# A change to a kernel

A Trainium2 kernel in raw Bass. Each change is traced through the code before it is run; then its result is given, and at the end why.

## The inputs

From the reference program:

~~~python
D_MODEL = 2048
BATCH = 1
SEQ = 256
DEPTH = 1
POOL_WINDOWS = (2, 4, 8, 16)
POOL_GROUPS = 4
POOL_WIDTH = D_MODEL // 2
POOL_GROUP_DIM = POOL_WIDTH // POOL_GROUPS
GLA_HEADS = 4
GLA_KEY_DIM = D_MODEL // 2
GLA_VALUE_DIM = D_MODEL
GLA_HEAD_K = GLA_KEY_DIM // GLA_HEADS
GLA_HEAD_V = GLA_VALUE_DIM // GLA_HEADS
GLA_GATE_RANK = 16
GLA_GATE_TAU = 16.0
GLA_CHUNK = 64
D_FF = -(-8 * D_MODEL // (3 * 256)) * 256
N_BRANCHES = 2
EPS = 1e-6
IN_SIZES = (POOL_WIDTH, GLA_KEY_DIM, GLA_KEY_DIM, GLA_VALUE_DIM, GLA_GATE_RANK, GLA_VALUE_DIM, N_BRANCHES * D_MODEL)
D_IN = sum(IN_SIZES)
DEPTH_2 = 2
MEM_TOKENS = 256
ROPE_THETA = 10000.0
Q_BLOCK = 128
MLA_HEADS = D_MODEL // 256
QK_NOPE_DIM = 128
QK_ROPE_DIM = 64
QK_HEAD_DIM = QK_NOPE_DIM + QK_ROPE_DIM
V_HEAD_DIM = 128
Q_LORA_RANK = D_MODEL // 4
KV_LORA_RANK = D_MODEL // 8
MLA_WIDTH = MLA_HEADS * V_HEAD_DIM
CONV_WIDTH = D_MODEL // 4
CONV_K = 3
MEM_HEADS = 4
MEM_HEAD_DIM = D_MODEL // 16
def setup_inputs(seed=0):
    out = dict(first_inputs(seed))
    for name, value in second_inputs(seed + 1).items():
        if name != "x":
            out[name + "_2"] = value
    return out
def setup_inputs(seed=0):
    import zlib
    import numpy as np
    out = dict(_drawn_inputs(seed))
    spreads = {}
    factors = {'b_branch_gates': 8.0,
     'q_norm_g_2': 8.0,
     'kv_norm_g_2': 8.0,
     'mem_norm_g_2': 8.0,
     'post_norm_g_2': 3.627}
    for name, (base, spread) in spreads.items():
        noise = np.random.default_rng([zlib.crc32(name.encode()), seed]).standard_normal(out[name].shape)
        drawn = base * np.exp(spread * noise) if base else spread * noise
        out[name] = __import__('jax').numpy.asarray(drawn.astype(out[name].dtype))
    for name, factor in factors.items():
        out[name] = (out[name] * factor).astype(out[name].dtype)
    return out
~~~

## The kernel

This version passes the check below. Parts that the changes do not touch are left out, as marked.

~~~python
from contextlib import ExitStack
import numpy as np
import concourse.bass as bass
from concourse import mybir
F32 = mybir.dt.float32
F32R = mybir.dt.float32r
I32 = mybir.dt.int32
ACT = mybir.ActivationFunctionType
ALU = mybir.AluOpType
AX = mybir.AxisListType
T = 256
DM = 2048
KD = DM // 128
# ... lines 14 to 22 stand in the diff
for _n, _w in (("mix_pre", 16), ("ffn_pre", 16), ("pre0", 16), ("pre1", 16), ("mem0", 16), ("mem1", 16),
               ("q0", 4), ("q1", 4), ("kv0", 2), ("kv1", 2), ("gla", 4), ("pool", 8), ("conv0", 12), ("conv1", 12)):
    GAINS[_n] = (_at, _w)
    _at += _w
G_END = _at
def shape_constants():
    c = np.zeros((128, C_END), np.float32)
    c[:, C_ID:C_ID + 128] = np.eye(128, dtype=np.float32)
    for l, m in enumerate(LEVELS):
# ... lines 32 to 44 stand in the diff
    for g, w in enumerate((2, 4, 8, 16)):
        for t in range(256):
            lo = max(t + 1 - w, 0)
            pm[lo:t + 1, g, t] = 1.0 / (t + 1 - lo)
            pm[t, g, t] -= 1.0
    pool = pm.astype(np.float32).reshape(2, 128, 1024).transpose(1, 0, 2).reshape(128, 2048)
    return c, np.ascontiguousarray(pool)
class Queues:
    def __init__(self, nc, ctx):
        self.nc, self.ctx = nc, ctx
        self.engines = {"sync": nc.sync, "gpsimd": nc.gpsimd, "scalar": nc.scalar, "vector": nc.vector,
                        "tensor": nc.tensor}
# ... lines 57 to 63 left out
    def put(self, engine, stage, fn, waits, by=1):
        sem = self.sem(stage)
        need = {}
        for w in waits:
            if w is not None:
                need[w[0]] = max(need.get(w[0], 0), w[1])
        for name, value in need.items():
            if self.waited[engine].get(name, 0) < value:
# ... lines 72 to 76 left out
    def pe(self, fn, *waits, stage="pe_bg"):
        return self.put("tensor", stage, fn, waits)
    def dve(self, fn, *waits, stage="dve_bg"):
        return self.put("vector", stage, fn, waits)
    def act(self, fn, *waits, stage="act_bg"):
        return self.put("scalar", stage, fn, waits)
    def pool(self, fn, *waits, stage="pool"):
        return self.put("gpsimd", stage, fn, waits)
    def dma(self, stage, out, in_, *waits):
        return self.put("sync", stage, lambda e: e.dma_start(out, in_), waits, by=16)
class Halves:
    def __init__(self, h, l):
        self.h, self.l, self.ready, self.read = h, l, {}, None
# ... lines 90 to 92 left out
        self.n = sum(w for _, w in cols)
        self.renews = ()
def turns(n):
    for _ in range(n):
        yield
def build(nc, a, cst, cpool, gains, out):
    with ExitStack() as ctx:
        q = Queues(nc, ctx)
        base = 1152
        def at(name, shape, off, dt=F32):
            return nc.alloc_sbuf_tensor_at(name, shape, dt, offset=base + int(off * 1024))
        ident = at("ident", [128, 128], 0)
# ... lines 105 to 113 stand in the diff
        RA, RB, RC = 68, 100, 132
        def halves(name, nk, off_h, off_l):
            return Halves(at(name + "h", [128, nk, T], off_h, F32R), at(name + "l", [128, nk, T], off_l, F32R))
        pm = [ctx.enter_context(nc.psum_tensor(f"pm{i}", [128, 2, 512], F32)) for i in range(2)]
        pb = {i: ctx.enter_context(nc.psum_tensor(f"pb{i}", [128, 512], F32)) for i in (4, 5, 6, 7)}
        pm_free = [(), ()]
        bank_free = {4: (), 5: (), 6: (), 7: ()}
        busy = set()
        done = {}
        def acquire(*banks):
            for b in banks:
                if b not in busy:
                    busy.add(b)
                    return b
            return None
        def release(b, *tokens):
            bank_free[b] = tokens
            busy.discard(b)
# ... lines 132 to 136 left out
        def spawn(g):
            gens.append(g)
# ... lines 139 to 144 left out
        def until(cond):
            n = 0
            while not cond():
                assert gens and n < 20000, "nothing left to wait for"
# ... lines 149 to 153 left out
        t_c = [q.dma("d_c0", ident[:, :], cst[:, C_ID:C_ID + 128])]
        def split(ps_view, dst, kt0, n, gname, gi, toks):
            if gname is None:
                h = q.act(lambda e: e.activation(dst.h[:, kt0:kt0 + n, :], ps_view, ACT.Copy), *toks, stage="act_h")
                return q.dve(lambda e: e.tensor_tensor(dst.l[:, kt0:kt0 + n, :], ps_view,
                                                       dst.h[:, kt0:kt0 + n, :].bitcast(F32), ALU.subtract),
                             h, stage="dve_l")
            for j in range(n):
                h = q.act(lambda e, j=j: e.activation(dst.h[:, kt0 + j, :], ps_view[:, j, :], ACT.Copy,
                                                      scale=gcol(gname, gi + j)), *toks, t_gain, stage="act_h")
            for j in range(n):
                l = q.dve(lambda e, j=j: e.scalar_tensor_tensor(
                    dst.l[:, kt0 + j, :], ps_view[:, j, :], gcol(gname, gi + j),
                    dst.h[:, kt0 + j, :].bitcast(F32), ALU.mult, ALU.subtract), h, t_gain, stage="dve_l")
            return l
        def transposes(src, toks, nft, dst, kt0, gname=None, gi=0, free=(), after=None, lead=2):
            pending = None
            yield from turns(lead)
            def evacuate(p):
                b, i, n, t = p
                view = pb[b][:, 0:n * T].rearrange("p (n t) -> p n t", t=T)
                l = split(view, dst, kt0 + i, n, gname, gi + i, (t, *free))
                release(b, l)
                for j in range(n):
                    dst.ready[kt0 + i + j] = l
            for i in range(0, nft, 2):
                n = min(2, nft - i)
                while (b := acquire(6, 7)) is None:
                    if pending:
                        evacuate(pending)
                        pending = None
                    yield
                def run(e, i=i, n=n, b=b):
                    for j in range(n):
                        for half in range(2):
                            o = j * T + half * 128
                            ins = e.transpose(pb[b][:, o:o + 128], src(i + j, half), ident[:, :])
                    return ins
                t = q.pe(run, t_c[0], *bank_free[b], *toks(i), *(toks(i + 1) if n == 2 else ()), stage="pe_t")
                if pending:
                    evacuate(pending)
                pending = (b, i, n, t)
                if after is not None:
                    after(t)
                yield
            evacuate(pending)
        def copy_transposed(src, toks, nft, dst, put, free=(), after=None):
            yield from turns(2)
            for i in range(0, nft, 2):
                n = min(2, nft - i)
                while (b := acquire(6, 7)) is None:
                    yield
                def run(e, i=i, n=n, b=b):
                    for j in range(n):
                        for half in range(2):
                            o = j * T + half * 128
                            ins = e.transpose(pb[b][:, o:o + 128], src(i + j, half), ident[:, :])
                    return ins
                t = q.pe(run, t_c[0], *bank_free[b], *toks, stage="pe_t")
                yield
                view = pb[b][:, 0:n * T].rearrange("p (n t) -> p n t", t=T)
                c = q.act(lambda e, i=i, n=n, view=view: e.activation(dst(i, n), view, ACT.Copy), t, *free)
                release(b, c)
# ... lines 217 to 219 left out
        def rstd(parts, n, toks, into):
            width = parts[1]
            s = parts[0]
            if n > 1:
                r = stat(2)
                t = q.dve(lambda e: e.tensor_reduce(r, s.rearrange("p (h c) -> p h c", h=2), AX.X, ALU.add), *toks)
# ... lines 226 to 229 left out
            t = q.dve(lambda e: e.tensor_scalar(v, s2, 1.0 / width, EPS, ALU.mult, ALU.add), *toks)
            return q.pool(lambda e: e.tensor_tensor(into, v, neg_half, ALU.pow), t, t_nh)
        junk_t = [None]
        def squares(src, ssout, *toks):
            n = 1
            for d in src.shape[1:]:
                n *= d
            junk_t[0] = q.act(lambda e: e.activation(junk[:, 0:n], src, ACT.Square, accum_out=ssout),
                              *toks, junk_t[0])
            return junk_t[0]
# ... lines 240 to 242 left out
        def load(j):
# ... lines 244 to 247 left out
            for ap, w in g.cols:
                loads[j] = q.dma(f"d_w{j % NRAW}", r[:, :, o:o + w],
                                 ap[kts[0] * 128:(kts[-1] + 1) * 128, :].rearrange("(k p) n -> p k n", p=128), free)
                o += w
        def emit_split(j):
# ... lines 253 to 256 left out
            if g.gain is None:
                th = q.act(lambda e: e.activation(h[:, 0:n], r[:, 0:n], ACT.Copy), loads[j], free, stage="act_w")
                tl = q.dve(lambda e: e.tensor_tensor(l[:, 0:n], r[:, 0:n], h[:, 0:n].bitcast(F32), ALU.subtract),
                           th, stage="dve_w")
            else:
                for i, k in enumerate(kts):
                    s = slice(i * g.n, (i + 1) * g.n)
                    th = q.act(lambda e, s=s, k=k: e.activation(h[:, s], r[:, s], ACT.Copy, scale=gcol(g.gain, k)),
                               loads[j], free, t_gain, stage="act_w")
                for i, k in enumerate(kts):
                    s = slice(i * g.n, (i + 1) * g.n)
                    tl = q.dve(lambda e, s=s, k=k: e.scalar_tensor_tensor(
                        l[:, s], r[:, s], gcol(g.gain, k), h[:, s].bitcast(F32), ALU.mult, ALU.subtract),
                        th, t_gain, stage="dve_w")
            split_done.append(tl)
            if j + NRAW < len(slabs):
                load(j + NRAW)
        def stream(groups):
            for g in groups:
                for i in range(0, len(g.kts), g.per):
                    slabs.append((g, g.kts[i:i + g.per]))
# ... lines 278 to 284 left out
            for g in groups:
                until(lambda: pm_free[pair] is not None)
                acc, free = pm[pair], pm_free[pair]
                pm_free[pair] = None
                first, last = g.kts[0], g.kts[-1]
                for i in range(0, len(g.kts), g.per):
# ... lines 291 to 294 left out
                    for m, k in enumerate(kts):
                        until(lambda: k in g.act.ready)
                        def run(e, k=k, m=m, h=h, l=l):
                            s = slice(m * g.n, (m + 1) * g.n)
                            for half in range(2):
                                t = slice(half * 128, half * 128 + 128)
# ... lines 301 to 303 left out
                                ins = e.matmul(o, g.act.l[:, k, t], h[:, s], start=False, stop=(k == last))
                            return ins
                        tok = q.pe(run, split_done[n], g.act.ready[k], *free, stage="pe_w")
                        free = ()
                        pump()
                    pe_done.append(tok)
                    n += 1
                g.act.read = tok
                for act in g.renews:
                    act.ready.clear()
# ... lines 314 to 324 left out
        t_x = [q.dma(f"d_xc{c}", X0[:, :, c * 512:(c + 1) * 512], x_in[:, :, c * 512:(c + 1) * 512]) for c in range(4)]
        t_gain = q.dma("d_g", gain[:, :], gains)
        neg_half = stat(2)
        t_nh = q.pool(lambda e: e.memset(neg_half, -0.5))
# ... lines 329 to 331 left out
        def start():
# ... lines 333 to 335 left out
            for i, _ in enumerate(g):
                if i < 8:
                    half, c = i // 4, i % 4
                    toks.append(squares(X0[:, half, c * 512:(c + 1) * 512], ss1[:, half * 4 + c:half * 4 + c + 1], t_x[c]))
# ... lines 340 to 345 left out
        p_tm = at("p_tm", [128, 2, 1024], RB)
        dT = at("dT", [128, 8, T], RB + 16)
        poolM = at("poolM", [128, 2, 4, T], RC + 16)
        wpool = at("wpool", [128, 8, T], RC + 24)
        paT = halves("paT", 8, RC + 32, RC + 40)
        def fin_p(c):
            def fin(acc, tok, free_now):
# ... lines 353 to 355 left out
                for half in range(2):
                    t = q.act(lambda e, half=half: e.activation(
                        p_tm[:, half, c * 512:(c + 1) * 512], acc[:, half, :], ACT.Copy, scale=rs1[:, half:half + 1]),
                        tok, done["rs1"])
                free_now(t)
                yield from turns(2)
                for i in range(2):
                    ft0 = 4 * c + 2 * i
                    while (b := acquire(4, 5)) is None:
                        yield
                    def run(e, ft0=ft0, b=b):
                        for j in range(2):
                            for h in range(2):
                                ins = e.matmul(pb[b][:, j * T:(j + 1) * T], p_tm[:, h, (ft0 + j) * 128:(ft0 + j + 1) * 128],
                                               poolM[:, h, ft0 // 2, :], start=(h == 0), stop=(h == 1))
                        return ins
                    t1 = q.pe(run, t, done["pm"], *bank_free[b])
                    yield
                    t2 = q.dve(lambda e, ft0=ft0, b=b: e.tensor_copy(
                        dT[:, ft0:ft0 + 2, :], pb[b][:, :].rearrange("p (n t) -> p n t", t=T)), t1)
                    def run2(e, ft0=ft0, b=b):
                        for j in range(2):
                            for h in range(2):
                                ins = e.matmul(pb[b][:, j * T:(j + 1) * T], wpool[:, ft0 + h, j * 128:(j + 1) * 128],
                                               dT[:, ft0 + h, :], start=(h == 0), stop=(h == 1))
                        return ins
                    yield from turns(2)
                    t3 = q.pe(run2, t2, done["wp"])
                    yield
                    l = split(pb[b][:, :].rearrange("p (n t) -> p n t", t=T), paT, ft0, 2, "pool", ft0, (t3,))
                    release(b, l)
                    paT.ready[ft0] = paT.ready[ft0 + 1] = l
                    done["pool_pe"] = t3
                    done["pool_dve"] = l
# ... lines 390 to 395 stand in the diff
        glrT = at("glrT", [32, T], 218.5)
        def constants():
            done["pm"] = q.dma("d_pm", poolM[:, :, :, :].rearrange("p a g t -> p (a g t)"), cpool)
            yield from turns(4)
            done["wp"] = q.dma("d_wp", wpool[:, :, :], a["w_pool"][0].rearrange("g (c p) d -> p (g c) d", p=128))
            yield from turns(4)
# ... lines 402 to 410 stand in the diff
            while "rs1" not in done:
                yield
            for half in range(2):
                t = q.act(lambda e, half=half: e.activation(glr[:, half, :], acc[:, half, 0:16], ACT.Copy,
                                                            scale=rs1[:, half:half + 1]), tok, done["rs1"])
            free_now(t)
            yield from turns(2)
            while (b := acquire(6, 7)) is None:
                yield
            def run(e):
                for half in range(2):
                    ins = e.transpose(pb[b][0:16, half * 128:half * 128 + 128], glr[:, half, :], ident[:, :])
                return ins
            t = q.pe(run, t, t_c[0], *bank_free[b], stage="pe_t")
            yield
            t = q.dve(lambda e: e.tensor_copy(glrT[0:16, :], pb[b][0:16, 0:T]), t, t_one)
            release(b, t)
            yield from turns(2)
            tl = []
            for i in range(4):
                half, c = i // 2, i % 2
                while (b := acquire(4, 5)) is None:
                    yield
                t1 = q.pe(lambda e, half=half, c=c, b=b: e.matmul(
                    pb[b][:, :], glrT[0:17, half * 128:half * 128 + 128], wgu[:, c * 512:(c + 1) * 512],
                    start=True, stop=True), t, done["wgu"], *bank_free[b])
                yield
                lo = la[:, half, c * 512:(c + 1) * 512]
                t2 = q.dve(lambda e, lo=lo, b=b: e.tensor_scalar(lo, pb[b][:, :], 0.0, None, ALU.min), t1)
                tm = latmp[:, i, :]
                t3 = q.dve(lambda e, lo=lo, tm=tm, b=b: e.scalar_tensor_tensor(tm, lo, -2.0, pb[b][:, :],
                                                                               ALU.mult, ALU.add), t2)
                release(b, t3)
                yield
                t4 = q.act(lambda e, tm=tm: e.activation(tm, tm, ACT.Exp, scale=-1.0), t3)
                tl.append((lo, tm, t2, t4))
            yield
            ends = []
            for lo, tm, t2, t4 in tl:
# ... lines 450 to 458 stand in the diff
        oTp = [halves(f"oT{h}", 4, RC + 8 * h, RC + 8 * h + 4) for h in range(4)]
        class Heads:
            read = None
            ready = {}
            class part:
                def __init__(self, which):
                    self.which = which
                def __getitem__(self, i):
                    p, k, t = i
                    return (oTp[k // 4].h if self.which == "h" else oTp[k // 4].l)[p, k % 4, t]
            h, l = part("h"), part("l")
        oT = Heads()
        oT.ready = {}
        STG = [at(f"stg{i}", [128, 2, 512], 180 + 4 * i) for i in range(2)]
# ... lines 473 to 486 stand in the diff
                if ring4_free[i] is not None:
                    f = ring4_free[i]
                    ring4_free[i] = None
                    return i, f
            return None
        def fin_qk(h):
            def fin(acc, tok, free_now):
                while done["head"] < h - 2 or (s := take4()) is None:
                    yield
                i, f = s
                S = ring4[i]
                for half in range(2):
# ... lines 499 to 506 stand in the diff
                    hin[h, "q" if ft < 2 else "k"] = c
# ... lines 508 to 514 stand in the diff
                for half in range(2):
                    t = q.act(lambda e, half=half: e.activation(HV[h][:, half, :], acc[:, half, :], ACT.Copy,
                                                                scale=rs1[:, half:half + 1]), tok, done["rs1"],
                              done["x0T"], done["x0sq"], done["pool_pe"])
                free_now(t)
                hin[h, "v"] = t
                yield
                spawn(head(h))
            return fin
        rsil = {}
        def fin_r(h):
            def fin(acc, tok, free_now):
                while (s := take4()) is None:
                    yield
                i, f = s
                for half in range(2):
                    t = q.act(lambda e, half=half: e.activation(ring4[i][:, half, :], acc[:, half, :], ACT.Silu,
                                                                scale=rs1[:, half:half + 1]), tok, *f)
                free_now(t)
                rsil[h] = (i, t)
                yield
# ... lines 536 to 542 stand in the diff
            busy.update((4, 5))
# ... lines 544 to 681 stand in the diff
            if h == 3:
                done["gla_end"] = to
            oT_h = oTp[h]
            oT_h.ready = {}
            lastt = []
            yield from transposes(lambda ft, half: R[:, half, ft * 128:(ft + 1) * 128], lambda ft: on, 4, oT_h, 0,
                                  "gla", 0, free=(to,), after=lastt.append)
            ring4_free[ri] = (lastt[-1],)
            for k in range(4):
                oT.ready[h * 4 + k] = oT_h.ready[k]
            done["oT", h] = True
        mixT = halves("mixT", 16, RB, RB + 16)
# ... lines 694 to 698 left out
        def fin_gate(c, br):
            i = bi_n[0] % 2
            bi_n[0] += 1
            def fin(acc, tok, free_now):
                bt = q.dma(f"d_bi{i}", BI[i][:, :], b_br[br:br + 1, c * 512:(c + 1) * 512].broadcast_to([128, 512]),
                           bi_free[i])
                while (s := take4()) is None:
# ... lines 706 to 708 left out
                for half in range(2):
                    t = q.dve(lambda e, half=half: e.scalar_tensor_tensor(
                        G[:, half, :], acc[:, half, :], rs1[:, half:half + 1], BI[i][:, :], ALU.mult, ALU.add), tok, bt, *f)
# ... lines 712 to 718 left out
        def fin_branch(c, br):
            def fin(acc, tok, free_now):
# ... lines 721 to 724 left out
                t = q.dve(lambda e: e.tensor_tensor(G[:, :, :], acc[:, :, :], G[:, :, :], ALU.mult), tok, tg)
# ... lines 726 to 732 left out
                t = q.dve(lambda e: e.tensor_tensor(G0[:, :, :], G0[:, :, :], G[:, :, :], ALU.add), t, done["ga", c])
                ring4_free[r] = (t,)
                lastt = []
                yield
                yield from transposes(lambda ft, half: G0[:, half, ft * 128:(ft + 1) * 128], lambda ft: (t,), 4, mixT,
                                      4 * c, free=(done["gla_end"],), after=lastt.append)
                ring4_free[r0] = (lastt[-1],)
                done["mix", c] = lastt[-1]
            return fin
        X = at("X", [128, 2, DM], RC)
# ... lines 743 to 746 left out
        mkT = [at(f"mkT{l}", [128, 4, T], 200 + 8 * l) for l in range(2)]
        mv = [at(f"mv{l}", [128, 2, 512], 204 + 8 * l) for l in range(2)]
        x2T = halves("x2T", 16, RB, RB + 16)
        def fin_out(c, WOt, BCt, bct, ssq, tag, prior=()):
            def fin(acc, tok, free_now):
# ... lines 752 to 754 left out
                for half in range(2):
                    w.append(squares(acc[:, half, :], ssq[:, half * 4 + c:half * 4 + c + 1], tok))
                cs = slice(c * 512, (c + 1) * 512)
                for half in range(2):
                    t = q.dve(lambda e, half=half: e.tensor_tensor(WOt[:, half, cs], acc[:, half, :], BCt[:, cs], ALU.mult),
# ... lines 760 to 764 left out
        def residual(tag, WOt, Xt, ssq, xt, dstT, gname, sq_next, rs_next, free, out_dma=False):
            while any((tag, c) not in done for c in range(4)) or (tag == "wo1" and "X" not in done):
# ... lines 767 to 771 left out
            def add(c):
                cs = slice(c * 512, (c + 1) * 512)
                for half in range(2):
                    txs[c, half] = q.dve(lambda e, half=half: e.scalar_tensor_tensor(
                        Xt[:, half, cs], WOt[:, half, cs], r[:, half:half + 1], Xt[:, half, cs], ALU.mult, ALU.add),
                        tr, done[tag, c][0], xt())
            if out_dma:
                o = out.rearrange("b (h p) d -> p (b h) d", p=128)
                for c in range(4):
                    add(c)
                    for half in range(2):
                        done["out"] = q.dma("d_out", o[:, half, c * 512:(c + 1) * 512],
# ... lines 784 to 786 left out
            add(0)
            for c in range(4):
                if c < 3:
                    add(c + 1)
                yield from transposes(lambda ft, half: Xt[:, half, (4 * c + ft) * 128:(4 * c + ft + 1) * 128],
                                      lambda ft: (txs[c, 0], txs[c, 1]), 4, dstT, 4 * c, gname, 4 * c, free=free(),
                                      after=lastt.append, lead=0)
                for half in range(2):
                    sq.append(squares(Xt[:, half, c * 512:(c + 1) * 512],
# ... lines 796 to 799 left out
        def bcast(name, dst, src, *w):
            done[name] = q.dma("d_bc", dst[:, :], src.broadcast_to([128, DM]), *w)
        def reload_x(w):
            for c in range(4):
                yield from turns(3)
                t = q.dma("d_x", X[:, :, c * 512:(c + 1) * 512], x_in[:, :, c * 512:(c + 1) * 512], *w)
            done["X"] = t
        def mem_prep():
            while ("mix", 3) not in done:
                yield
            yield from turns(8)
# ... lines 811 to 813 left out
            tm = []
            for c in range(4):
                yield from turns(3)
                tm.append(q.dma(f"d_m{c}", MEM[:, :, c * 512:(c + 1) * 512], m_in[:, :, c * 512:(c + 1) * 512], *w))
# ... lines 818 to 821 left out
            for _ in transposes(lambda ft, half: MEM[:, half, ft * 128:(ft + 1) * 128], lambda ft: (tm[ft // 4],), 16, memT, 0,
                                free=(hT.read,), lead=2):
                if i < 8:
                    half, c = i // 4, i % 4
                    sq.append(squares(MEM[:, half, c * 512:(c + 1) * 512], ssm[:, half * 4 + c:half * 4 + c + 1], tm[c]))
# ... lines 827 to 830 left out
        MST = [at(f"mst{i}", [128, 2, 512], 188 + 4 * i) for i in range(2)]
        def fin_mk(l):
            def fin(acc, tok, free_now):
                while "rsm" not in done:
                    yield
                S = MST[l]
                for half in range(2):
                    t = q.act(lambda e, half=half: e.activation(S[:, half, :], acc[:, half, :], ACT.Copy,
                                                                scale=rsm[:, half:half + 1]), tok, done["rsm"])
# ... lines 840 to 842 left out
                yield from copy_transposed(lambda ft, half: S[:, half, ft * 128:(ft + 1) * 128], (t,), 4,
                                           lambda i, n: mkT[l][:, i:i + n, :], put)
            return fin
        def fin_mv(l):
            def fin(acc, tok, free_now):
                while "rsm" not in done:
                    yield
                for half in range(2):
                    t = q.act(lambda e, half=half: e.activation(mv[l][:, half, :], acc[:, half, :], ACT.Copy,
                                                                scale=rsm[:, half:half + 1]), tok, done["rsm"])
# ... lines 853 to 857 left out
        FST = [at(f"fst{i}", [128, 2, 512], RC + 32 + 4 * i) for i in range(2)]
# ... lines 859 to 863 left out
        def take2(free_list):
            for i in range(len(free_list)):
                if free_list[i] is not None:
# ... lines 867 to 871 left out
        def fin_fgate(c):
            def fin(acc, tok, free_now):
                while (s := take2(fst_free)) is None or ("rs", "wo1") not in done:
                    yield
                i, f = s
                for half in range(2):
                    t = q.act(lambda e, half=half: e.activation(FST[i][:, half, :], acc[:, half, :], ACT.Silu,
                                                                scale=rs2[:, half:half + 1]), tok, done["rs", "wo1"], *f)
# ... lines 880 to 883 left out
        def fin_fup(c, part, kt0):
            def fin(acc, tok, free_now):
# ... lines 886 to 888 left out
                S = FST[i]
                for half in range(2):
                    t = q.dve(lambda e, half=half: e.scalar_tensor_tensor(
                        S[:, half, :], acc[:, half, :], rs2[:, half:half + 1], S[:, half, :], ALU.mult, ALU.mult), tok, tg)
# ... lines 893 to 903 left out
        def fin_down(part, c):
            def fin(acc, tok, free_now):
                cs = slice(c * 512, (c + 1) * 512)
# ... lines 907 to 950 left out
        def rope_tables():
# ... lines 952 to 989 left out
            ts = t
# ... lines 991 to 999 left out
        def rope(src, dst, heads, toks, free):
# ... lines 1001 to 1008 left out
            t1 = q.dve(lambda e: e.tensor_tensor(v[1], x2, sb_, ALU.mult))
            q.dve(lambda e: e.tensor_tensor(v[2], x2, cb, ALU.mult))
            t2 = q.dve(lambda e: e.tensor_tensor(v[3], x1, sb_, ALU.mult))
# ... lines 1012 to 1017 left out
        def layer(l):
# ... lines 1019 to 1035 left out
            def fin_ql(acc, tok, free_now):
# ... lines 1037 to 1039 left out
                S = S2[i]
                for half in range(2):
                    t = q.act(lambda e, half=half: e.activation(S[:, half, :], acc[:, half, :], ACT.Copy,
                                                                scale=rs[:, half:half + 1]), tok, rs_tok(), *f, *prior())
# ... lines 1044 to 1051 left out
            def fin_kv(acc, tok, free_now):
# ... lines 1053 to 1055 left out
                S = S2[i]
                for half in range(2):
                    t = q.act(lambda e, half=half: e.activation(S[:, half, 0:320], acc[:, half, 0:320], ACT.Copy,
                                                                scale=rs[:, half:half + 1]), tok, rs_tok(), *f, *prior())
# ... lines 1060 to 1107 left out
            def attend(lane, scores, keys, v, scale, gate_ap, gate_key, kt, extra):
# ... lines 1109 to 1112 left out
                P, PT = Pt[lane], PTt[lane]
# ... lines 1114 to 1367 left out
        def G(act, w, c0, n, fin, kts=k16, per=2, gain=None):
            return Group(act, [(w[:, c0:c0 + n], n)], kts, per, fin, gain)
        groups = [G(hT, w_in, o_p + 512 * c, 512, fin_p(c)) for c in range(2)]
        groups.append(G(hT, w_in, o_g, 16, fin_g, per=16))
# ... lines 1372 to 1476 left out
~~~

## The check

Each version is built for the chip and then run in the instruction-level simulator with its race detector on. The run must end, and the outputs must be finite and agree with the reference within bounds. A version can fail by a data race, a semaphore race, a deadlock, NaN or inf, wrong values, a read of memory that it has not written, or a refusal by the build. The simulator fills memory that was never written with NaN and refuses most reads of bytes that still belong to an earlier tile.

## Change 1, to the kernel above

~~~diff
--- before.py
+++ after.py
@@ -14,9 +14,9 @@
 DFF = 5632
 EPS = 1e-6
 NRAW, NSPLIT, AHEAD = 6, 4, 3
-LEVELS = (32, 16, 8, 4, 2, 1)
+LEVELS = (64, 32, 16, 8, 4, 2, 1)
 TWO_PI = 6.283185307179586
-C_ID, C_M, C_MASK, C_DEC, C_INV = 0, 128, 128 + 896, 128 + 2 * 896, 256 + 2 * 896
+C_ID, C_M, C_MASK, C_INV = 0, 128, 128 + 1536, 128 + 1536 + 448
 C_END = C_INV + 32
 GAINS = {}
 _at = 0
@@ -32,13 +32,14 @@
         for i in range(128):
             ref = (i // (2 * m)) * 2 * m + m - 1
             lo, hi = (ref + 1, i) if i > ref else (i + 1, ref)
-            c[lo:hi + 1, C_M + l * 128 + i] = 1.0 / 16.0
+            for o in ((l,) if l < 4 else (l, l + 4)):
+                c[lo:hi + 1, C_M + o * 128 + i] = 1.0 / 16.0
             if i <= ref:
-                c[i, C_MASK + l * 128 + ref + 1:C_MASK + l * 128 + ref + 1 + m] = 1.0 / 16.0
+                o = C_MASK + l * 64 + (i // (2 * m)) * m
+                c[i, o:o + m] = 1.0 / 16.0
     for i in range(128):
-        c[(i // 64) * 64:i + 1, C_M + 6 * 128 + i] = 1.0 / 16.0
-        c[i, C_MASK + 6 * 128 + i] = 1.0 / 16.0
-        c[i + 1:(i // 64) * 64 + 64, C_DEC + i] = 1.0 / 16.0
+        c[i + 1:, C_M + 7 * 128 + i] = 1.0 / 16.0
+        c[:i + 1, C_M + 11 * 128 + i] = 1.0 / 16.0
     inv = 1.0 / (np.float32(10000.0) ** (np.arange(0, 64, 2, dtype=np.float32) / np.float32(64)))
     c[:, C_INV:C_INV + 32] = inv.astype(np.float32)
     pm = np.zeros((256, 4, 256), np.float64)
@@ -105,9 +106,9 @@
         gain = at("gain", [128, G_END], 0.5)
         st = at("st", [128, 256], 1.5)
         junk = at("junk", [128, 512], 2.5)
-        cM = at("cM", [128, 896], 4.5)
-        cMask = at("cMask", [128, 7, 128], 8)
-        cDec = at("cDec", [128, 128], 11.5)
+        cM = at("cM", [128, 1536], 208.5, F32R)
+        cM0 = at("cM0", [128, 1536], 188)
+        cMask = at("cMask", [128, 448], 4.5)
         raw = [at(f"raw{i}", [128, 1024], 12 + 4 * i) for i in range(NRAW)]
         wh = [at(f"wh{i}", [128, 1024], 36 + 4 * i, F32R) for i in range(NSPLIT)]
         wl = [at(f"wl{i}", [128, 1024], 52 + 4 * i, F32R) for i in range(NSPLIT)]
@@ -390,6 +391,8 @@
                     yield
             return fin
         la = at("la", [128, 2, 1024], RB + 8)
+        laH = at("laH", [128, 2, 1024], RB, F32R)
+        laL = at("laL", [128, 2, 1024], RB + 8, F32R)
         latmp = at("latmp", [128, 4, 512], RB + 24)
         wgu = at("wgu", [17, 1024], 214.5)
         glr = at("glr", [128, 2, 16], 219.5)
@@ -402,9 +405,10 @@
             q.dma("d_wgu", wgu[0:16, :], a["w_gate_up"][0])
             done["wgu"] = q.dma("d_wgu", wgu[16:17, :], a["b_gate"])
             yield
-            q.dma("d_cm", cM[:, :], cst[:, C_M:C_M + 896])
-            q.dma("d_cm", cMask[:, :, :].rearrange("p a b -> p (a b)"), cst[:, C_MASK:C_MASK + 896])
-            done["cM"] = q.dma("d_cm", cDec[:, :], cst[:, C_DEC:C_DEC + 128])
+            q.dma("d_cm", cM0[:, :], cst[:, C_M:C_M + 1536])
+            t = q.dma("d_cm", cMask[:, :], cst[:, C_MASK:C_MASK + 448])
+            yield from turns(4)
+            done["cM"] = q.dve(lambda e: e.tensor_copy(cM[:, :], cM0[:, :]), t)
         late_loads.append(constants)
         t_one = q.dve(lambda e: e.memset(glrT[:, :], 1.0))
         def fin_g(acc, tok, free_now):
@@ -450,9 +454,15 @@
                 t5 = q.act(lambda e, tm=tm: e.activation(tm, tm, ACT.Ln, bias=1.0), t4)
                 ends.append((lo, tm, t2, t5))
             yield
-            for lo, tm, t2, t5 in ends:
+            while 7 not in paT.ready:
+                yield
+            for i, (lo, tm, t2, t5) in enumerate(ends):
+                half, cs = i // 2, slice((i % 2) * 512, (i % 2) * 512 + 512)
                 t6 = q.dve(lambda e, lo=lo, tm=tm: e.tensor_tensor(lo, lo, tm, ALU.subtract), t2, t5)
-            done["la"] = t6
+                t7 = q.act(lambda e: e.activation(laH[:, half, cs], lo, ACT.Copy), t6, done["pool_pe"])
+                t8 = q.dve(lambda e: e.tensor_tensor(laL[:, half, cs], lo, laH[:, half, cs].bitcast(F32), ALU.subtract), t7)
+                yield
+            done["la"] = t8
         HV = [at(f"hv{h}", [128, 2, 512], RC + 8 * h) for h in range(4)]
         HQ = [at(f"hq{h}", [128, 2, T], RC + 8 * h + 4) for h in range(4)]
         HK = [at(f"hk{h}", [128, 2, T], RC + 8 * h + 6) for h in range(4)]
@@ -473,14 +483,9 @@
         G2 = [at(f"g2{i}", [128, 2, 512], 200.5 + 4 * i) for i in range(2)]
         ring4 = [STG[0], STG[1], G2[0], G2[1]]
         ring4_free = [(), (), (), ()]
-        Sst = at("Sst", [128, 2, 512], 188)
-        AT = at("AT", [128, 2, 128], 192)
-        TMP = at("TMP", [128, 7, 128], 193)
-        ktm = [at(f"ktm{i}", [128, 2, T], 208.5 + 2 * i) for i in range(2)]
-        kexp = at("kexp", [128, 2, T], 212.5)
-        E = at("E", [128, 2, 7, T], RB + 16)
-        eg = at("eg", [128, 2, 4], 220)
-        ktm_free = [None, None]
+        TMP = at("TMP", [128, 2, 448], 188)
+        AT = at("AT", [128, 3, 128], 192)
+        E = at("E", [128, 2, 8, T], RB + 16)
         hin = {}
         def take4():
             for i in range(4):
@@ -499,8 +504,6 @@
                     t = q.act(lambda e, half=half: e.activation(S[:, half, :], acc[:, half, :], ACT.Copy,
                                                                 scale=rs1[:, half:half + 1]), tok, done["rs1"], *f)
                 free_now(t)
-                tk = q.dve(lambda e: e.tensor_copy(ktm[h % 2][:, :, :], S[:, :, 256:512]), t, ktm_free[h % 2])
-                hin[h, "ktm"] = tk
                 w = (done["x0T"], done["x0sq"], done["pool_pe"])
                 last = []
                 def put(ft, c, tr):
@@ -508,7 +511,7 @@
                     last.append(tr)
                 yield from copy_transposed(lambda ft, half: S[:, half, ft * 128:(ft + 1) * 128], (t,), 4,
                                            lambda i, n: (HQ if i == 0 else HK)[h][:, :, :], put, free=w)
-                ring4_free[s[0]] = (tk, last[-1])
+                ring4_free[s[0]] = (last[-1],)
             return fin
         def fin_v(h):
             def fin(acc, tok, free_now):
@@ -536,7 +539,7 @@
             return fin
         done["head"] = -1
         done["e_free"] = ()
-        done["S_free"] = None
+        done["at_free"] = None
         def head(h):
             while done["head"] != h - 1 or "la" not in done or (4 in busy) or (5 in busy):
                 yield
@@ -544,138 +547,109 @@
             Q, K, V = HQ[h], HK[h], HV[h]
             fr = {4: bank_free[4], 5: bank_free[5]}
             lat = done["la"]
-            te = []
             pending = None
-            def decay_exp(b, ft, half, lo, n, t1):
+            def decay_exp(b, ft, half, lo, t1):
                 ts = slice(half * 128, half * 128 + 128)
-                t = q.act(lambda e: e.activation(E[:, ft, lo:lo + n, ts],
-                                                 pb[b][:, 0:n * 128].rearrange("p (l t) -> p l t", l=n), ACT.Exp),
+                t = q.act(lambda e: e.activation(E[:, ft, lo:lo + 4, ts],
+                                                 pb[b][:, :].rearrange("p (l t) -> p l t", l=4), ACT.Exp),
                           t1, *done["e_free"])
                 fr[b] = (t,)
                 return t
             for ft in range(2):
                 for half in range(2):
                     c0 = h * 256 + ft * 128
-                    for b, lo, n in ((4, 0, 4), (5, 4, 3)):
-                        t1 = q.pe(lambda e: e.matmul(pb[b][:, 0:n * 128], la[:, half, c0:c0 + 128],
-                                                     cM[:, lo * 128:(lo + n) * 128], start=True, stop=True),
-                                  lat, done["cM"], *fr[b])
+                    for b, lo, o in ((4, 0, 0), (5, 4, 512 + 512 * half)):
+                        def sums(e):
+                            e.matmul(pb[b][:, :], laH[:, half, c0:c0 + 128], cM[:, o:o + 512], start=True, stop=False)
+                            return e.matmul(pb[b][:, :], laL[:, half, c0:c0 + 128], cM[:, o:o + 512], start=False, stop=True)
+                        t1 = q.pe(sums, lat, done["cM"], *fr[b])
                         if pending:
-                            te = (decay_exp(*pending),)
-                        pending = (b, ft, half, lo, n, t1)
+                            decay_exp(*pending)
+                        pending = (b, ft, half, lo, t1)
                         yield
-            te = (decay_exp(*pending),)
+            te = decay_exp(*pending)
             yield
-            def dec(e):
-                for half in range(2):
-                    ins = e.matmul(pb[4][:, half * T:half * T + T], cDec[:, :], la[:, half, h * 256:h * 256 + 256],
-                                   start=True, stop=True)
-                return ins
-            t1 = q.pe(dec, *fr[4])
-            done["la_read"] = t1
-            xt = []
-            for l, m in enumerate(LEVELS):
+            for l, m in enumerate((*LEVELS, 128)):
                 v = E[:, :, l, :].rearrange("p f (b s m) -> p f b s m", s=2, m=m)
                 for s, src, key in ((0, K, "k"), (1, Q, "q")):
                     sv = src[:, :, :].rearrange("p f (b s m) -> p f b s m", s=2, m=m)
                     for f in range(2):
                         tx = q.dve(lambda e, v=v, sv=sv, s=s, f=f: e.tensor_tensor(
-                            v[:, f, :, s, :], v[:, f, :, s, :], sv[:, f, :, s, :], ALU.mult), *te, hin[h, key])
+                            v[:, f, :, s, :], v[:, f, :, s, :], sv[:, f, :, s, :], ALU.mult), te, hin[h, key])
                 if l % 2 == 1:
                     yield
-            ge = E[:, :, 6, :].rearrange("p f (c t) -> p f c t", c=4)
-            t5 = q.dve(lambda e: e.tensor_copy(eg[:, :, :], ge[:, :, :, 63]), *te, done["S_free"])
-            qe = E[:, :, 6, :]
-            t6 = q.dve(lambda e: e.scalar_tensor_tensor(qe, Q[:, :, :], 1.0 / 16.0, qe, ALU.mult, ALU.mult), t5)
-            t2 = q.act(lambda e: e.activation(kexp[:, :, :], pb[4][:, :].rearrange("p (h f) -> p h f", h=2), ACT.Exp),
-                       t1, hin.get("kexp"))
-            kd = ktm[h % 2]
-            tk = q.dve(lambda e: e.tensor_tensor(kd[:, :, :], kd[:, :, :], kexp[:, :, :], ALU.mult), t2, hin[h, "ktm"])
-            hin["kexp"] = tk
-            fr = {4: (t2,), 5: fr[5]}
+            yield from turns(2)
+            while (b2 := acquire(6, 7)) is None:
+                yield
+            def levels(e, half, b):
+                ts = slice(half * 128, half * 128 + 128)
+                for l, m in enumerate(LEVELS):
+                    for ft in range(2):
+                        rhs = E[:, ft, l, ts].rearrange("p (b s m) -> p b s m", s=2, m=m)[:, :, 1, :]
+                        ins = e.matmul(pb[b][:, l * 64:l * 64 + 64], E[:, ft, l, ts], rhs, start=(ft == 0), stop=(ft == 1))
+                return ins
+            def blocks(e):
+                for half in range(2):
+                    ts = slice(half * 128, half * 128 + 128)
+                    for ft in range(2):
+                        e.matmul(pb[b2][:, ts], K[:, ft, ts], Q[:, ft, ts], start=(ft == 0), stop=(ft == 1))
+                for ft in range(2):
+                    ins = e.matmul(pb[b2][:, 256:384], E[:, ft, 7, 0:128], E[:, ft, 7, 128:256], start=(ft == 0),
+                                   stop=(ft == 1))
+                return ins
+            tb = q.pe(blocks, hin[h, "k"], hin[h, "q"], tx, *bank_free[b2])
+            tl = [q.pe(lambda e: levels(e, half, 4 + half), tx, *fr[4 + half]) for half in range(2)]
             yield
+            tc = q.dve(lambda e: e.tensor_scalar(AT[:, 2, :], pb[b2][:, 256:384], 1.0 / 16.0, None, ALU.mult), tb,
+                       done["at_free"])
+            ta = []
             for half in range(2):
-                ts = slice(half * 128, half * 128 + 128)
-                def prod(e, b, ls):
-                    for n, l in enumerate(ls):
-                        for ft in range(2):
-                            lhs = E[:, ft, l, ts] if l < 6 else K[:, ft, ts]
-                            rhs = E[:, ft, l, ts] if l < 6 else Q[:, ft, ts]
-                            ins = e.matmul(pb[b][:, n * 128:n * 128 + 128], lhs, rhs, start=(ft == 0), stop=(ft == 1))
-                    return ins
-                t1 = q.pe(lambda e: prod(e, 4, range(0, 4)), t6, *fr[4])
-                t2 = q.pe(lambda e: prod(e, 5, range(4, 7)), *fr[5])
-                yield
-                t3 = q.dve(lambda e: e.tensor_tensor(TMP[:, 0:4, :], pb[4][:, :].rearrange("p (l t) -> p l t", l=4),
-                                                     cMask[:, 0:4, :], ALU.mult), t1, done.get("tmp"))
-                t4 = q.dve(lambda e: e.tensor_tensor(TMP[:, 4:7, :], pb[5][:, 0:384].rearrange("p (l t) -> p l t", l=3),
-                                                     cMask[:, 4:7, :], ALU.mult), t2)
-                fr = {4: (t3,), 5: (t4,)}
-                ta = q.dve(lambda e, half=half: e.tensor_reduce(AT[:, half, :], TMP[:, :, :].rearrange("p l t -> p t l"),
-                                                                AX.X, ALU.add), t3, t4, done["S_free"])
-                done["tmp"] = ta
-                yield
-            ts_ = None
+                ta.append(q.dve(lambda e: e.scalar_tensor_tensor(
+                    AT[:, half, :], pb[b2][:, half * 128:half * 128 + 128], 1.0 / 16.0, ident[:, :], ALU.mult, ALU.mult),
+                    tb, t_c[0], done["at_free"]))
+            release(b2, tc, ta[1])
+            tm = []
+            for half in range(2):
+                tm.append(q.dve(lambda e: e.tensor_tensor(TMP[:, half, :], pb[4 + half][:, 0:448], cMask[:, :], ALU.mult),
+                                tl[half], done["cM"], done.get("tmp")))
+                fr[4 + half] = (tm[half],)
+            for l, m in enumerate(LEVELS):
+                for half in range(2):
+                    v = AT[:, half, :].rearrange("p (b s m) -> p b s m", s=2, m=m)[:, :, 1, :]
+                    ta[half] = q.dve(lambda e: e.tensor_tensor(
+                        v, v, TMP[:, half, l * 64:l * 64 + 64].rearrange("p (b m) -> p b m", m=m), ALU.add),
+                        ta[half], tm[half])
+                if l % 3 == 2:
+                    yield
+            done["tmp"] = ta[1]
+            yield from turns(2)
             osq = stat(2)
             ors = stat(2)
             on = []
-            last_s_read = None
             while h not in rsil:
                 yield
             ri, rt = rsil[h]
             R = ring4[ri]
-            for half in range(2):
-                tsl = slice(half * 128, half * 128 + 128)
-                to = q.pe(lambda e, half=half: e.matmul(pb[4][:, :], AT[:, half, :], V[:, half, :], start=True, stop=False,
-                                                        skip_group_check=True), ta, hin[h, "v"], *fr[4])
-                for sub in range(2):
-                    c = half * 2 + sub
-                    rows = slice(sub * 64, sub * 64 + 64)
-                    tok64 = slice(c * 64, c * 64 + 64)
-                    if c > 0:
-                        def inter(e, rows=rows, tok64=tok64):
-                            for ft in range(2):
-                                ins = e.matmul(pb[4][rows, :], E[:, ft, 6, tok64], Sst[:, ft, :], start=False,
-                                               stop=(ft == 1), skip_group_check=True)
-                            return ins
-                        to = q.pe(inter, ts_)
-                        last_s_read = to
-                    if c < 3:
-                        while (b2 := acquire(6, 7)) is None:
-                            yield
-                        t1s = []
-                        for ft, b in ((0, 5), (1, b2)):
-                            t1s.append(q.pe(lambda e: e.matmul(
-                                pb[b][:, :], kd[rows, half, ft * 128:ft * 128 + 128], V[rows, half, :],
-                                start=True, stop=True), tk, *(fr[5] if b == 5 else bank_free[b])))
-                        yield
-                        for ft, b in ((0, 5), (1, b2)):
-                            if c == 0:
-                                t2 = q.dve(lambda e: e.tensor_copy(Sst[:, ft, :], pb[b][:, :]), t1s[ft], done["S_free"])
-                            else:
-                                t2 = q.dve(lambda e: e.scalar_tensor_tensor(
-                                    Sst[:, ft, :], Sst[:, ft, :], eg[:, ft, c:c + 1], pb[b][:, :], ALU.mult, ALU.add),
-                                    t1s[ft], ts_, last_s_read)
-                            if b == 5:
-                                fr[5] = (t2,)
-                            else:
-                                release(b, t2)
-                        ts_ = t2
-                        yield from turns(2)
-                yield
-                ts2 = squares(pb[4][:, :], osq[:, half:half + 1], to)
+            to0 = q.pe(lambda e: e.matmul(pb[4][:, :], AT[:, 0, :], V[:, 0, :], start=True, stop=True),
+                       ta[0], hin[h, "v"], *fr[4])
+            def second(e):
+                e.matmul(pb[5][:, :], AT[:, 2, :], V[:, 0, :], start=True, stop=False)
+                return e.matmul(pb[5][:, :], AT[:, 1, :], V[:, 1, :], start=False, stop=True)
+            to = q.pe(second, tc, ta[1], *fr[5])
+            yield
+            for half, tok in ((0, to0), (1, to)):
+                po = pb[4 + half]
+                ts2 = squares(po[:, :], osq[:, half:half + 1], tok)
                 v1, r1 = stat(1), ors[:, half:half + 1]
-                t = q.dve(lambda e, half=half, v1=v1: e.tensor_scalar(v1, osq[:, half:half + 1], 1.0 / 512, EPS,
-                                                                      ALU.mult, ALU.add), ts2)
-                t = q.pool(lambda e, v1=v1, r1=r1: e.tensor_tensor(r1, v1, neg_half[:, 0:1], ALU.pow), t)
-                yield
-                t = q.dve(lambda e, half=half, r1=r1: e.scalar_tensor_tensor(
-                    R[:, half, :], pb[4][:, :], r1, R[:, half, :], ALU.mult, ALU.mult), t, rt)
+                t = q.dve(lambda e: e.tensor_scalar(v1, osq[:, half:half + 1], 1.0 / 512, EPS, ALU.mult, ALU.add), ts2)
+                t = q.pool(lambda e: e.tensor_tensor(r1, v1, neg_half[:, 0:1], ALU.pow), t)
+                yield
+                t = q.dve(lambda e: e.scalar_tensor_tensor(
+                    R[:, half, :], po[:, :], r1, R[:, half, :], ALU.mult, ALU.mult), t, rt)
                 on.append(t)
-                fr[4] = (t,)
+                fr[4 + half] = (t,)
             done["e_free"] = (to,)
-            done["S_free"] = to
-            ktm_free[h % 2] = to
+            done["at_free"] = to
             release(4, *fr[4])
             release(5, *fr[5])
             done["head"] = h
~~~

### Trace

1. Inventory, in diff order.
 - Constants: LEVELS gains 64, C_DEC goes, C_M is 1536 wide, C_MASK 448.
 - shape_constants: decay blocks 0..11, compact masks.
 - SBUF: cM moves to 208.5 as F32R; cM0 added at 188; cMask shrinks at 4.5.
 - laH (RB) and laL (RB+8) added.
 - constants(): two d_cm DMAs, then a DVE copy.
 - fin_g: waits for paT.ready[7], then splits la.
 - Sst, ktm, kexp, eg removed; TMP 188, AT 192, E grows to 8 levels.
 - fin_qk: ktm copy and its token removed.
 - head: F32R sums, levels, blocks, assembly of AT, two output products in banks 4 and 5.

2. Constant columns. Bank 4 takes cM[0:512], levels 0..3. Bank 5 takes `512 + 512 * half`: half 0 gives blocks 4,5,6,7 and half 1 gives 8,9,10,11. Levels 4,5,6 are written at `(l, l + 4)`, so 8,9,10 are copies. Block 7 is `c[i + 1:]`, the decay from key i to the end of the half; block 11 is `c[:i + 1]`, from the start to query i. C_END = 128+1536+448+32 = 2144. Both DMAs slice inside it. Columns agree.

3. Masks. Level m=64, row 10: ref=63, offset 0, columns 0..63. Level m=4, row 18: block 2, ref=19, offset 8, columns 8..11. The rhs `[:, :, 1, :]` packs queries as b*m+j, so block 2 is at 8..11. Level m=1, row 126: offset 63, the last column. Row 127 is above its ref and stays zero. At m=64, row 100 holds Q times decay but its mask is zero. The 1/16 is applied once in each mask, in tc and in the diagonal term.

4. Coverage of pairs. Inside a half, two different positions separate at exactly one level of 64..1. The diagonal comes from K·Q times ident, with decay one. Across halves, level index 7 with m=128 has b=1: s=0 multiplies tokens 0..127 by K with suffix decay, s=1 multiplies 128..255 by Q with prefix decay. `E[:, ft, 7, 0:128]` against `128:256` gives key rows and query columns, and `AT[:, 2, :]` pairs with `V[:, 0, :]`. This replaces the removed state recurrence; all exponents stay nonpositive.

5. Space in KiB. cM: 208.5+6 = 214.5, where wgu starts. cM0: 188..194. TMP: 3.5, ends 191.5. AT: 192..193.5. E: 2*8*256*4 = 16 KiB, 116..132, ending where HV[0] begins. cMask ends 6.25, below raw at 12. STG ends 188. The top printed tile, glr, is unmoved, so the total does not grow.

6. Is cM0 overwritten by TMP or AT before the copy reads it? `sums` waits done["cM"], its results lead through exp and tx to tb and tl, and tc and tm wait those. Closed. The two d_cm DMAs share a semaphore, but the wait is for the second token, the full 32, so both must have landed.

7. Does laH destroy p_tm, which has the same 8 KiB at RB? fin_g holds until `7 in paT.ready`, set by fin_p(1) for ft0=6; then t7 waits done["pool_pe"]. That token counts on pe_bg, with the p_tm products earlier in the PE stream, where matmuls complete in order. Could fin_p(0) lag behind fin_p(1)? It is spawned first and its accumulator must be freed before fin_g's group is computed; two accumulators serve them. fin_g adds eight elementwise rounds before this point. No lag is visible. The wait for paT needs only banks 4 and 5, which fin_g has released, so it cannot close a cycle.

8. laL occupies la's exact bytes. t6 finishes la, t7 reads it on ACT, t8 waits t7 and writes each element over the one it reads. t8 is the next DVE operation for that slice, and the other slices are disjoint. The old la is not read later: sums uses laH and laL only. Both F32R operands are written as F32R by ACT or DVE, and cM by the DVE copy; 1/16 survives rounding.

9. E grows over the last 2 KiB of latmp (124..132). t6 reads latmp before done["la"], and every exp follows sums, which waits lat. In the next head, exp waits e_free=to; levels and blocks are earlier PE instructions. dT at 116..124 is read by run2, the pool_pe token; closed by t7. mixT over RB waits gla_end=to of head 3.

10. Exp loop, banks: trip 1 bank 4; trip 2 bank 5, then exp of 4 sets fr[4]; trip 3 bank 4 waits fr[4]; trip 8 bank 5, exp after the loop. te is the last act_bg token, so it covers all eight.

11. PSUM groups. In levels each pair ft 0,1 finishes before the next start clears the bank's bits; finished sums keep their data. blocks does likewise at 0, 128, 256. Levels fill 448 of 512 columns and DVE reads only 0:448. In `second`, one start then one add in bank 5. Each instruction's products lie in one bank.

12. Readers of the banks. b2 is read by tc and both first ta, all after tb, and released on tc and ta[1]. tm[half] waits tl[half]; to0 waits fr[4]=tm[0], to waits fr[5]=tm[1]. ACT squares reads bank 4 or 5 after to0 or to; DVE reads it after the pool token, which follows ts2. No pair is unordered.

13. AT chain: each add waits the preceding ta[half] and tm[half], so the same-engine read after write carries a semaphore. Seven levels run for both halves; to0 waits the final ta[0]. AT rewrites in the next head wait at_free=to. TMP rewrites wait done["tmp"]=ta[1]. V's readers end at to, which guards oT.

14. Ring and banks: S in fin_qk is now read only by PE, so last[-1] suffices. Head holding 4 and 5 while asking for 6 or 7 also meets transposes that evacuate without 4 or 5, so they release.

15. Operands: vector instructions take one PSUM tensor at most; levels' moving operand has 64 elements against a 64-column output, with fp32 on both sides. Whether the builder wants equal rank is not shown. Left-out lines could still name done["la_read"]; no printed line does.

16. Weighing: no fault follows from the printed lines. The riskiest new access is laH over p_tm, closed by `while 7 not in paT.ready` with `done["pool_pe"]` on t7. The version is expected to pass, with residual doubt on the strided moving operand and unprinted uses.

Verdict before the run: it passes the check (chance of passing: 84 in 100).

### Result

The version passed the check.

## Why change 1 passed

A near version failed with a data race:

~~~text
PsumBankConflict: PSUM bank conflict (core 0): DVE READ(pb6) and the earlier Activation READ(pb6) both use PSUM bank 6, partitions 0-31, and nothing orders them: the earlier instruction is Activation instruction #113 and engine DVE is only synchronized with Activation instructions through #112.
Prior Instruction I-1574 : ACT Activation wait:S[pe_bg]>=21 out=[dt.float32@AT_119_set+256:[[384, 128], [1, 128]]] in=[dt.float32@pb6_set+256:[[512, 128], [1, 128]], 0, 0.0625, 0] func=ActivationFunctionType.Copy  update:S[act_bg]++1
[cut]
~~~

From that version to this one:

~~~diff
--- before.py
+++ after.py
@@ -601,5 +601,5 @@
             tl = [q.pe(lambda e: levels(e, half, 4 + half), tx, *fr[4 + half]) for half in range(2)]
             yield
-            tc = q.act(lambda e: e.activation(AT[:, 2, :], pb[b2][:, 256:384], ACT.Copy, scale=1.0 / 16.0), tb,
+            tc = q.dve(lambda e: e.tensor_scalar(AT[:, 2, :], pb[b2][:, 256:384], 1.0 / 16.0, None, ALU.mult), tb,
                        done["at_free"])
             ta = []
~~~

The easiest place to break is `b2`, the bank from `acquire(6, 7)`. The products of `blocks` in it are read three times: by `tc` at columns 256:384, and by the two first `ta` instructions at 0:128 and 128:256. All three wait on `tb`, but no `ta` waits on `tc`. In this version `tc` is `q.dve(lambda e: e.tensor_scalar(...))`, so all three readers sit on one in-order VectorE queue and no two engines read the bank. `release(b2, tc, ta[1])` then holds back the next PE writer.

In the near version `tc` was `q.act(...)`. The message prints that ACT read of `pb6_set+256` into `AT_119_set+256`, and says that DVE is synchronized only through Activation #112 while this read is #113. The DVE reader's text is cut; it is likely the first `ta`. Disjoint columns do not help.

The deciding rule is in the message, and the Trainium skill's PSUM page agrees: two engines may not access one bank and quadrant together, reads against reads included.

Elsewhere, `laH` lands on `p_tm`, held back by `while 7 not in paT.ready` and `done["pool_pe"]`. `cM0` is read before `TMP` and `AT` overwrite it, through `done["cM"]`, `sums`, `te`, `tx`, and `tb` or `tl`.

On a chip. No chip run of this version is shown, and a pass in the simulator leaves that open.

The trace in hindsight. The forecast was right. Step 12 looked at the deciding bank, but said only "all after tb" and "No pair is unordered". The conclusion is true, yet a shared wait on `tb` would hold for the failing version too; the missing fact is that `tc` and `ta` share VectorE. Steps 6 and 9 closed the reuse of memory properly, and step 7 named the two guards on `p_tm`.

Step 7's "eight elementwise rounds" are two loops: `for i in range(4)`, four trips, and the `Ln` loop over `tl`, four more.

Step 15 left open the rank of the strided operand in `levels` and possible unprinted uses of `done["la_read"]`. The pass settles both for the build and the simulator. Step 7's claim on how far `fin_p(0)` can lag rested partly on left-out scheduling lines.

To carry over. When several instructions read different columns of one PSUM bank and quadrant after the same producer token, check which engine each runs on: readers on one in-order engine are safe together, while ScalarE and VectorE readers need an order between them.
